# A change to a kernel

A Trainium2 kernel in raw Bass. Each change is traced through the code before it is run; then its result is given, and at the end why.

## The inputs

From the reference program:

~~~python
D_MODEL = 1024
BATCH = 1
SEQ = 512
DEPTH = 1
EPS = 1e-6
CHUNK = 128
SSD_INNER = D_MODEL
SSD_HEADDIM = 64
SSD_HEADS = SSD_INNER // SSD_HEADDIM
SSD_GROUPS = 2
SSD_STATE = 128
SSD_CONV = 4
SSD_CONV_DIM = SSD_INNER + 2 * SSD_GROUPS * SSD_STATE
LRU_WIDTH = D_MODEL
LRU_BLOCKS = 4
LRU_BLOCK = LRU_WIDTH // LRU_BLOCKS
LRU_CONV = 4
LRU_C = 8.0
RET_HEADS = 4
RET_QK_DIM = D_MODEL // (2 * RET_HEADS)
RET_V_DIM = D_MODEL // RET_HEADS
RET_WIDTH = RET_HEADS * RET_V_DIM
ROPE_BASE = 10000.0
FFN_DIM = 3 * D_MODEL
FFN_CONV = 3
N_BRANCHES = 3
IN_SPLITS = (SSD_INNER, SSD_CONV_DIM, SSD_HEADS, LRU_WIDTH, LRU_WIDTH,
             RET_HEADS * RET_QK_DIM, RET_HEADS * RET_QK_DIM, RET_WIDTH, RET_WIDTH,
             N_BRANCHES * D_MODEL)
IN_PROJ_DIM = sum(IN_SPLITS)
DEPTH_2 = 2
N_A_LAYERS = DEPTH_2 // 2
N_B_LAYERS = DEPTH_2 - N_A_LAYERS
D_FF = 2816
FFN_HALF = 0.5
MEM_TOKENS = 256
MEM_HEADS = 4
MEM_HEAD_DIM = 64
MEM_WIDTH = MEM_HEADS * MEM_HEAD_DIM
def setup_inputs(seed=0):
    out = dict(first_inputs(seed))
    for name, value in second_inputs(seed + 1).items():
        if name != "x":
            out[name + "_2"] = value
    return out
def setup_inputs(seed=0):
    import zlib
    import numpy as np
    out = dict(_drawn_inputs(seed))
    spreads = {}
    factors = {'ssd_conv_b': 2.708,
     'ssd_norm': 3.94,
     'lru_b_a': 8.0,
     'lru_b_i': 8.0,
     'norm_ffn': 2.726,
     'ffn_conv_b': 3.8,
     'mem_norm_g_2': 8.0,
     'g_mem_q_2': 8.0,
     'g_mem_k_2': 8.0,
     'g_q_lora_2': 8.0,
     'g_q_nope_2': 8.0,
     'g_q_rope_2': 8.0,
     'kv_norm_g_2': 8.0,
     'g_ckv_2': 8.0,
     'g_k_nope_2': 8.0,
     'g_k_rope_2': 8.0}
    for name, (base, spread) in spreads.items():
        noise = np.random.default_rng([zlib.crc32(name.encode()), seed]).standard_normal(out[name].shape)
        drawn = base * np.exp(spread * noise) if base else spread * noise
        out[name] = __import__('jax').numpy.asarray(drawn.astype(out[name].dtype))
    for name, factor in factors.items():
        out[name] = (out[name] * factor).astype(out[name].dtype)
    return out
~~~

## The kernel

This version passes the check below. Parts that the changes do not touch are left out, as marked.

~~~python
from contextlib import ExitStack
import numpy as np
import concourse.bass as bass
from concourse import mybir
F32 = mybir.dt.float32
F32R = mybir.dt.float32r
I32 = mybir.dt.int32
ALU = mybir.AluOpType
ACT = mybir.ActivationFunctionType
AX = mybir.AxisListType
P = 128
S = 512
D = 1024
DT = D // P
CH = S // P
EPS = 1e-6
KB = 8
RAW, HL = 4, 2
BANKS = 4
AUX = 4
SSD_HEADS, SSD_P, SSD_GROUPS = 16, 64, 2
XBC = 12
LRU_BLOCKS, LRU_C = 4, 8.0
RET_HEADS, RET_DK = 4, 128
# ... lines 25 to 47 left out
        self.n, self.t, self.s, self.panels, self.tiles, self.units = n, t, s, panels, tiles, units
def schedule():
    out, n, t, s = {}, 0, 0, 0
    for name, panels, tiles, units in STAGES:
# ... lines 52 to 54 left out
ST, PANELS = schedule()
# ... lines 56 to 60 left out
def split_count(n):
    return sum(split_by_pool(m) == split_by_pool(n) for m in range(n + 1))
# ... lines 63 to 77 left out
    for rooted, (name, tiles, dim, cols, by_scalar, slots) in enumerate(SMALL_NORMS):
        n = SmallNorm()
        n.tiles, n.dim, n.cols, n.by_scalar, n.heads = tiles, dim, cols, by_scalar, P // dim if dim < P else 1
# ... lines 81 to 113 left out
        self.heads, self.chunks, self.u0, self.t0, self.width, self.scale = heads, chunks, u0, t0, width, scale
# ... lines 115 to 130 left out
        self.sem, self.n, self.reg = sem, 0, None
# ... lines 132 to 141 left out
def build(nc, A, out):
    with ExitStack() as ctx:
        def sb(stack, name, shape, dt=F32):
            return stack.enter_context(nc.sbuf_tensor(name, shape, dt))
        def sem(name):
            return ctx.enter_context(nc.semaphore(name))
# ... lines 148 to 150 left out
        h_hi = sb(ctx, "h_hi", [P, DT, S], F32R)
        h_lo = sb(ctx, "h_lo", [P, DT, S], F32R)
        x = sb(ctx, "x", [P, DT, S])
        stage = sb(ctx, "stage", [P, 2, S])
        tmp = sb(ctx, "tmp", [P, 4, S])
# ... lines 156 to 163 left out
        with ExitStack() as one:
            with ExitStack() as r1:
                xb = sb(r1, "xb", [P, DT, S])
                xb_hi = sb(r1, "xb_hi", [P, DT, S], F32R)
                xb_lo = sb(r1, "xb_lo", [P, DT, S], F32R)
# ... lines 169 to 186 left out
            with ExitStack() as r2:
                br_hi = sb(r2, "br_hi", [P, DT, S], F32R)
                br_lo = sb(r2, "br_lo", [P, DT, S], F32R)
                with ExitStack() as r3:
                    sg = sb(r3, "sg", [P, DT, S])
# ... lines 192 to 241 left out
        ps = ctx.enter_context(nc.psum_tensor("ps", [P, 8, S], F32))
# ... lines 243 to 245 left out
        half_rate, neg_rate, half_bias = small[:, 0:8], small[:, 64:72], (small[:, 48:56], small[:, 56:64])
# ... lines 247 to 249 left out
        states = [[tmp[:, 0], tmp[:, 1]], [tmp[:, 2], tmp[:, 3]], [spare[:, 0], spare[:, 1]]]
        x_squares = [tmp[:, k] for k in range(4)] + [stage[:, k] for k in range(2)] + [acc[:], spare[:, 0]]
        by_token = lambda ap: ap.rearrange("p a (b n) -> p (a b) n", n=MEM)
        mem1_hi, mem1_lo = by_token(h_hi[:, 4:8]), by_token(h_lo[:, 4:8])
        mem_k1, mem_v1 = (spare[:, j].rearrange("p (a n) -> p a n", n=MEM) for j in range(2))
        mem_vt1 = rstd[:].rearrange("p (a n) -> p a n", n=MEM)
        cq_hi, cq_lo = h_hi[:, 0:3], h_lo[:, 0:3]
# ... lines 257 to 261 left out
            def __getitem__(self, at):
                return self.first[:, at[1]] if at[1] < H2 else self.last[:, at[1] - H2]
        gain_loaded = sem("gain_loaded")
# ... lines 265 to 270 stand in the diff
        x_again = [sem(f"x_again{k}") for k in range(DT)]
        side_loaded = sem("side_loaded")
        out_stored = sem("out_stored")
# ... lines 274 to 277 left out
        panel_done = sem("panel_done")
        drained = sem("drained")
        posted = sem("posted")
        conv_done = sem("conv_done")
        dve_step = sem("dve_step")
# ... lines 283 to 302 left out
        grown_done = sem("grown_done")
# ... lines 304 to 331 left out
        mem_att = [
            Attention(mem_sems, MEM_HEADS, 2, 0, 0, all_keys, MEM_D ** -0.5, True, probs, p_tok, (ps[:, 5], ps[:, 6]),
# ... lines 334 to 340 left out
        mla_first = Attention(mla_sems, BESIDE, 1, 0, 0, causal_keys, QK_DIM ** -0.5, False, probs, p_tok,
                              (ps[:, 5], ps[:, 6]), (ps[:, 7],), (ps[:, 4],), 1, 144, lambda t: (h_hi[:, t], h_lo[:, t]))
        mla_rest = Attention(mla_sems, MLA_HEADS - BESIDE, 1, BESIDE * CH, BESIDE, causal_keys, QK_DIM ** -0.5, False, probs,
                             p_tok, (ps[:, 5], ps[:, 6], ps[:, 2], ps[:, 3]), (ps[:, 7], ps[:, 1]),
                             (ps[:, 0], ps[:, 4]), 2, 144, lambda t: (h_hi[:, BESIDE + t], h_lo[:, BESIDE + t]))
        assert mla_first.n == mem_att[1].n
        UNITS = [(of_mla, u) for u in range(mla_first.n) for of_mla in (False, True)]
        TAIL = 7
        IDENT, ONES = mat["ident"], mat["ones"]
        eps_col = small[:, 160:161]
# ... lines 351 to 356 stand in the diff
        GATES = {"f1_in": 12, "s0a_in": 36, "s0b_in": 58, "s1a_in0": 80, "s1a_in": 84, "s1b_in": 102}
        EARLY = {"s0a_in": 3}
        def repeat(eng, name, group, body, steps=None, peel=False, cut=None):
            times = ST[name].tiles // group
            tail = int(ST[name].n + ST[name].panels == PANELS)
# ... lines 362 to 381 left out
        def lo_of(n):
            return lo_by_pool if split_by_pool(n) else lo_ready
        block = ctx.enter_context(nc.Block())
        @block.sync
        def _(sp):
# ... lines 387 to 397 left out
            def load(n, i=None):
                sp.wait_ge(lo_of(n), at(split_count(n), i, RAW))
                src = wst[n + RAW] if i is None else wst[bass.ds(i * RAW + (n + RAW), 1)].rearrange("a p n -> (a p) n")
                sp.dma_start(raw[:, n % RAW], src).then_inc(w_loaded[n % RAW], 16)
# ... lines 402 to 412 left out
        def _(pool):
# ... lines 414 to 426 left out
            pool.wait_ge(posted, ST["br0"].s + 8)
            pool.dma_start(rope_r[:], A["rope_r"]).then_inc(side_loaded, 16)
            pool.wait_ge(side_loaded, 16)
            pool.dma_start(tmp[:], A["ret_decay"]).then_inc(side_loaded, 16)
            pool.wait_ge(side_loaded, 32)
            split_run("retention")
            for c in range(DT):
                pool.wait_ge(posted, ST["br2"].s + c + 1)
                k = c // 2 + RET_HEADS * (c % 2)
                pool.dma_start(x_in[:, k], A["x"][:, k]).then_inc(x_again[k], 16)
            pool.wait_ge(posted, ST["s0a_out"].s + 8)
# ... lines 438 to 441 left out
            pool.wait_ge(posted, ST["s1a_out"].s + 8)
# ... lines 443 to 448 left out
            for t in range(DT):
                pool.wait_ge(posted, last.s + t + 1)
# ... lines 451 to 453 left out
        def _(pe):
# ... lines 455 to 457 left out
            late = [0]
            def three(dst, hi_w, lo_w, hi_x, lo_x, first, last):
                nc.tensor.matmul(dst, hi_w, hi_x, start=first, stop=False)
                nc.tensor.matmul(dst, hi_w, lo_x, start=False, stop=False)
                return nc.tensor.matmul(dst, lo_w, hi_x, start=False, stop=last)
            def blocks(n, k):
                sl = slice(k * P, (k + 1) * P)
                return w_hi[:, n % HL, sl], w_lo[:, n % HL, sl]
            def bank_free(t, i=None, step=0):
                if t >= BANKS:
                    pe.wait_ge(drained, at(t - BANKS + 1, i, step))
            def tile_part(n, t, hi, lo, part, parts, ktiles, i=None, nstep=0, tstep=0, ready=None, cols=S, more=None,
                          between=None):
                pe.wait_ge(lo_of(n), at(split_count(n), i, nstep))
                if part == 0:
                    bank_free(t, i, tstep)
                ks = range(part * KB, min(part * KB + KB, ktiles))
                for k in ks:
                    if between and k == between[0]:
                        between[1]()
                    if ready:
                        pe.wait_ge(ready[0], ready[1](k))
                    if more and more[1](k):
                        pe.wait_ge(more[0], more[1](k))
                    mm = three(bank(t)[:, 0:cols], *blocks(n, k - part * KB), hi[:, k], lo[:, k],
                               k == 0, k == ktiles - 1)
                mm.then_inc(panel_done, 1)
            def gemm(name, hi, lo, ready=None, ktiles=KB, groups=None, after_first=None, more=None,
                     between=None):
                st, parts = ST[name], -(-ktiles // KB)
                def body(i, o):
                    first = i is not None or o == 0
                    for b in range(4):
                        for part in range(parts):
                            start = first and b == 0
                            tile_part(st.n + (4 * o + b) * parts + part, st.t + 4 * o + b, hi, lo, part, parts, ktiles,
                                      i, 4 * parts, 4, ready if start else None, more=more if start else None,
                                      between=between if start else None)
                        if after_first and i is None and o == b == 0:
                            after_first()
                if groups is None:
                    repeat(pe, name, 4, body, peel=after_first is not None)
                for o in groups or ():
                    body(None, o)
            def h_tile(k):
                return hs[0] - DT + k + 1
            def norm_sum(ready, value, cols=S, tiles=DT):
# ... lines 505 to 507 left out
                nc.tensor.matmul(ps[:, AUX, 0:cols], ONES, acc[:, 0:cols], start=True, stop=True).then_inc(ss_done, 1)
                norms[0] += 1
                hs[0] += tiles
            def late_sum(two=False):
                late[0] += DT
                norm_sum(tile_squared, late[0], tiles=0)
                if two:
                    nc.tensor.matmul(ps[:, AUX + 1], ONES, spare[:, 0], start=True, stop=True).then_inc(ss_done, 1)
# ... lines 516 to 538 left out
            def spread_norms(*names):
                for name in names:
# ... lines 541 to 543 left out
                    for c in range(n.cols // P):
                        for head in range(n.heads):
                            rows = slice(P // n.heads * head, P // n.heads * (head + 1))
# ... lines 547 to 567 left out
            def att_start(a, score, tiles):
                pe.wait_ge(aux_used, aux[0])
                pe.wait_ge(rms_done, norms[0])
                pe.wait_ge(drained, tiles)
# ... lines 572 to 595 left out
            def first_sum():
                pe.wait_ge(ones_loaded, 16)
                pe.wait_ge(squares_summed, 1)
                nc.tensor.matmul(ps[:, AUX], ONES, x_squares[0], start=True, stop=True).then_inc(ss_done, 1)
                norms[0] += 1
                hs[0] += DT
            st = ST["lru_x"]
            for j in range(DT):
                tile_part(st.n + j, st.t + j, u_hi, u_lo, 0, 1, KB, ready=(u_ready, lambda k: k + 1) if j == 0 else None,
                          between=(4, first_sum) if j == 2 else None)
            gemm("gate1", h_hi, h_lo, (h_ready, h_tile))
            st, conv0 = ST["lru"], 0
            pe.wait_ge(const_loaded, 32)
            for b in range(LRU_BLOCKS):
                n, t = st.n + 3 * b, st.t + 6 * b
# ... lines 611 to 623 stand in the diff
                st = ST["br1"]
                for j in range(first, last):
                    tile_part(st.n + j, st.t + j, br_hi, br_lo, 0, 1, KB,
                              ready=(posted, lambda k: ST["lru"].s + k + 1) if j == 0 else None)
# ... lines 628 to 670 left out
            def spread(hd):
                if hd >= 2:
                    pe.wait_ge(grown_done, hd - 1)
                sel = ident_r[0:16, hd:hd + 1].to_broadcast([16, P])
                dst = ps[:, 4 + hd % 2]
                nc.tensor.matmul(dst, sel, acs_hi[:], start=True, stop=False)
                nc.tensor.matmul(dst, sel, acs_lo[:], start=False, stop=True).then_inc(bcast_done, 1)
            def y_diag(hd):
                t, rows, feats = y_tile(hd // 2), slice(SSD_P * (hd % 2), SSD_P * (hd % 2) + SSD_P), slice(SSD_P * hd, SSD_P * hd + SSD_P)
                if hd % 2 == 0:
                    bank_free(t)
                pe.wait_ge(m_ready, hd + 1)
                for c in range(CH):
                    mm = nc.tensor.matmul(bank(t)[rows, P * c:P * c + P], xs_tok[:, c, feats],
                                          decay[:, hd % 4, P * c:P * c + P], start=True, stop=True)
                mm.then_inc(y_done, 1)
            def chunk_state(g, c, b):
                k = (CH - 1) * g + c
                pe.wait_ge(weighed, g + 1)
                if k >= 2:
# ... lines 691 to 719 stand in the diff
                if p:
                    y_carried(p - 1)
            y_carried(DT - 1)
            gemm("z", h_hi, h_lo, groups=(0, 1))
            gemm("v", h_hi, h_lo, groups=[0])
            norm_sum(posted, ST["z"].s + 8)
            gemm("v", h_hi, h_lo, groups=[1])
            gemm("br0", br_hi, br_lo, (h_ready, h_tile))
            gemm("qk", h_hi, h_lo)
            for j in range(DT):
                tile_part(ST["g"].n + j, ST["g"].t + j, h_hi, h_lo, 0, 1, KB)
                dst = aux_tile()
                pe.wait_ge(drained, ST["qk"].t + j + 1)
                nc.tensor.matmul(dst, mat["pair_turn"], qk[:, j], start=True, stop=True).then_inc(aux_done, 1)
                dst = aux_tile()
                pe.wait_ge(drained, ST["v"].t + j + 1)
# ... lines 736 to 775 left out
            def memory_turned(drained_to, v_in):
                for j in range(2):
                    pe.wait_ge(drained, drained_to - 1 + j)
# ... lines 779 to 848 left out
            for g in range(3):
                n, t = st.n + g, st.t + 4 * g
                pe.wait_ge(lo_of(n), split_count(n))
# ... lines 852 to 856 left out
                mm.then_inc(panel_done, 1)
# ... lines 858 to 862 left out
            for hd in range(MLA_HEADS):
                t = ST["v_turned"].t + hd
                bank_free(t)
                pe.wait_ge(drained, ST["ukv"].t + 2 * hd + 2)
# ... lines 867 to 873 left out
            for g in range(5):
                n, t = st.n + g, st.t + 2 * g
                pe.wait_ge(lo_of(n), split_count(n))
# ... lines 877 to 880 left out
                mm.then_inc(panel_done, 1)
# ... lines 882 to 895 left out
            pe.wait_ge(drained, ST["wo1"].t)
# ... lines 897 to 928 left out
            gemm("wo1", h_hi, h_lo, (mla_rest.pv_taken, lambda k: min(max(k + 1, MLA_HEADS - 1), MLA_HEADS)),
                 more=(mem_att[1].pv_taken, lambda k: mem_att[1].t0 + k - MLA_HEADS + 1 if k >= MLA_HEADS else 0),
                 groups=(0, 1))
            ffn("s1b", new_x("wo1"), h=(h2_hi, h2_lo), mid=(Joined(mid_hi, h_hi), Joined(mid_lo, h_lo)))
        @block.scalar
        def _(act):
            norms, aux = [0], [0]
            def split(n, i=None, step=0):
                if n >= PANELS:
                    return
                r = n % RAW
                act.wait_ge(w_loaded[r], at(16 * (n // RAW + 1), i, 4 * step))
# ... lines 941 to 949 stand in the diff
                return stage[:, s % 2]
            def gemm(name, dst, func=ACT.Copy, parts=1, groups=None):
                st = ST[name]
                def body(i, o):
                    for b in range(4):
                        for part in range(parts):
                            n = st.n + (4 * o + b) * parts + part
                            split(n + 1, i, 4 * parts)
                        drain(n, st.t + 4 * o + b, dst(4 * o + b, i), i, 4 * parts, 4, func)
                if groups is None:
                    repeat(act, name, 4, body)
                for o in groups or ():
                    body(None, o)
            def to_stage(name):
                return lambda c, i: stage_slot(ST[name].s + c, i, 4)
            def to_pad(name):
                def room(c, i):
                    cv = CV[name] + c
                    if cv >= 2:
                        act.wait_ge(conv_done, at(cv - 1, i, 4))
# ... lines 970 to 976 left out
            def square(name, tile):
                n = NORM[name]
                nc.scalar.activation(tmp[:, n.slots[0], 0:n.cols], tile, ACT.Square).then_inc(act_squared, 1)
            def roots(*names):
                for name in names:
# ... lines 982 to 984 left out
                    nc.scalar.activation(small[:, n.stats], ps[:, AUX + (aux[0] - 1) % 4, 0:n.stats.stop - n.stats.start],
                                         ACT.Sqrt, bias=eps_col, scale=1.0 / n.dim).then_inc(small_rms, 1)
            def memory_root(r):
                aux[0] += 1
                act.wait_ge(aux_done, aux[0])
                nc.scalar.activation(r[:, 0:MEM], ps[:, AUX + (aux[0] - 1) % 4, 0:MEM], ACT.Sqrt, bias=eps_col,
                                     scale=1.0 / D).then_inc(mem_rms, 1)
            def att_copy(a, u):
                w, hd, q = a.width(u), u // a.per_head, P * a.chunks * (u % a.per_head)
                act.wait_ge(a.pt_done, a.u0 + u + 1)
                src = a.turned[u % len(a.turned)][:, 0:a.chunks * w]
                nc.scalar.activation(a.p_tok[:, hd % 2, 0:w // P, q:q + P * a.chunks],
                                     src.rearrange("p (c n) -> p c n", n=P * a.chunks), ACT.Copy).then_inc(a.pt_copied, 1)
            def att_unit(a, u):
# ... lines 999 to 1009 left out
                if u == a.n - 1:
                    for late in range(a.n - a.lag, a.n):
                        att_copy(a, late)
            split(0)
            for k in range(DT):
                act.wait_ge(x_loaded[k], 16)
                nc.scalar.activation(x_squares[k], x[:, k], ACT.Square).then_inc(act_squared, 1)
# ... lines 1017 to 1034 stand in the diff
            act.wait_ge(lam_ready, 1)
            for b in range(LRU_BLOCKS):
                n, t = st.n + 3 * b, st.t + 6 * b
                split(n + 2)
                for m in range(2):
                    j = 2 * b + m
# ... lines 1041 to 1047 stand in the diff
                    nc.scalar.activation(tmp[:, m], tmp[:, m], ACT.Tanh, bias=half_rate[:, j:j + 1],
                                         scale=half_rate[:, j:j + 1]).then_inc(lru_gate, 1)
                split(n + 3)
                for m in range(2):
# ... lines 1052 to 1058 stand in the diff
            pad_of = to_pad("xbc")
            def silu(c, i=None):
                act.wait_ge(conv_done, at(CV["xbc"] + c + 1, i, 4))
                tile = pick(xbc, c, i, 4)
                nc.scalar.activation(tile, tile, ACT.Silu).then_inc(act_done, 1)
            def xbc_body(i, o):
                for b in range(4):
                    c = 4 * o + b
                    split(st.n + c + 1, i, 4)
                    drain(st.n + c, st.t + c, pad_of(c, i), i, 4, 4)
                    if c >= 2:
                        silu(c - 2, i)
            repeat(act, "xbc", 4, xbc_body, peel=True)
            n, t = ST["dt"].n, ST["dt"].t
            split(n + 1)
# ... lines 1074 to 1082 stand in the diff
            act.wait_ge(aux_used, aux[0] - DT)
            nc.scalar.activation(tok[:, 2:4], tok[:, 2:4], ACT.Exp).then_inc(tail_done, 1)
            act.wait_ge(posted, ST["br1"].s + DT)
            def gate_out(j):
                drain(st.n + j, st.t + (j if j < 2 else 2 * j - 1), sg[:, j])
            def pair_out(p):
                dst = stage_slot(st.s + p)
                act.wait_ge(y_done, 2 * p + 2)
                nc.scalar.activation(dst, bank(st.t + (2 + 2 * p if p < DT - 2 else DT + p)), ACT.Copy).then_inc(drained, 1)
                if p + 2 < DT:
                    gate_out(p + 2)
# ... lines 1094 to 1096 left out
            for hd in range(SSD_HEADS):
# ... lines 1098 to 1100 left out
                for c in range(CH):
                    ins = nc.scalar.activation(decay[:, hd % 4, P * c:P * c + P], ps[:, 4 + hd % 2, P * c:P * c + P], ACT.Relu,
                                               bias=acs_tok[:, 16 * c + hd:16 * c + hd + 1], scale=-1.0)
                ins.then_inc(fall_ready, 1)
                act.wait_ge(fall_ready, hd + 1)
                nc.scalar.activation(decay[:, hd % 4], decay[:, hd % 4], ACT.Exp, scale=-1.0).then_inc(decay_done, 1)
                p, rows = hd // 2, slice(SSD_P * (hd % 2), SSD_P * (hd % 2) + SSD_P)
                if p >= 4:
                    act.wait_ge(posted, st.s + p - 3)
# ... lines 1110 to 1118 stand in the diff
                half = sg[:, 4 * o:4 * o + 4]
                if o == 0:
                    nc.scalar.activation(half, half, ACT.Sigmoid).then_inc(gate0_ready, 1)
                else:
                    root()
                gemm("v", lambda c, i: pick(sgl, c, i, 4), groups=[o])
                if o == 1:
                    nc.scalar.activation(half, half, ACT.Sigmoid).then_inc(gate0_ready, 1)
            gemm("br0", to_stage("br0"))
            gemm("qk", lambda c, i: pick(qk, c, i, 4))
            st = ST["g"]
            for j in range(DT):
# ... lines 1131 to 1133 left out
                drain(st.n + j, st.t + j, sgl[:, j], func=ACT.Silu)
            st = ST["ret_y"]
            for hd in range(RET_HEADS):
                split(st.n + 2 * hd + 1)
                for j in range(2):
# ... lines 1139 to 1141 left out
                    nc.scalar.activation(dst, bank(t), ACT.Copy).then_inc(drained, 1)
                for j in range(2):
                    k = 2 * hd + j
                    drain(st.n + k, st.t + 4 * hd + 2 + j, qk[:, hd + 4 * j], func=ACT.Sigmoid)
# ... lines 1146 to 1150 left out
            def gates(name, func, ready, first=None):
                st = ST[name]
                early = EARLY.get(name, 0)
                def body(i, o):
                    for pr in range(2):
# ... lines 1156 to 1162 left out
                        nc.scalar.activation(tmp[:, s % 2], tmp[:, s % 2], func).then_inc(act_done, 1)
                repeat(act, name, 4, body, peel=first is not None)
            gates("f1_in", ACT.Gelu_apprx_tanh,
                  lambda c, i: act.wait_ge(conv_done, at(CV["f1_in"] + c + 1, i, 2)), root)
            gemm("f1_out", to_stage("f1_out"), parts=3)
            def silus(name, first=None):
                gates(name, ACT.Silu, lambda c, i: act.wait_ge(drained, at(ST[name].t + 2 * c + 1, i, 4)), first)
# ... lines 1170 to 1185 left out
            def memory(l, k, v_in, behind=None):
                st = ST[f"mem{l}"]
                for j in range(4):
                    split(st.n + j + 1)
                    if j == 0:
                        act.wait_ge(drained, st.t)
                    drain(st.n + j, st.t + j, k[:, j] if j < 2 else v_in[:, j - 2], cols=MEM)
# ... lines 1193 to 1221 left out
            for g in range(3):
                split(st.n + g + 1)
                if g == 0:
                    act.wait_ge(drained, st.t)
                for m in range(4):
                    hd = 2 * g + m // 2
                    drain(st.n + g, st.t + 4 * g + m, (q_nope if m % 2 else k_nope)[:, hd])
# ... lines 1229 to 1245 left out
            act.wait_ge(drained, st.t - MLA_HEADS)
            squares_of(0)
            for hd in range(MLA_HEADS):
                act.wait_ge(v_turned, hd + 1)
                nc.scalar.activation(v_mla[:, :, P * hd:P * hd + P],
                                     bank(ST["v_turned"].t + hd).rearrange("p (c n) -> p c n", n=P), ACT.Copy)\
                    .then_inc(drained, 1)
            squares_of(1)
            for g in range(5):
                if g:
                    split(st.n + g + 1)
                for m in range(min(2, st.tiles - 2 * g)):
# ... lines 1258 to 1260 left out
                    drain(st.n + g, st.t + k, q_nope[:, k] if k < MLA_HEADS else q_rope[:, k - MLA_HEADS])
                roots_of(g)
                if g == 2:
                    act.wait_ge(drained, st.t + 6)
# ... lines 1265 to 1284 left out
        def _(dve):
# ... lines 1286 to 1288 left out
            def done(ins):
                steps.up(ins)
                dve.wait_ge(dve_step, steps.value())
            def split(n, i=None, step=0):
                if n >= PANELS or split_by_pool(n):
                    return
                dve.wait_ge(hi_ready, at(n + 1, i, step))
                v.tensor_tensor(w_lo[:, n % HL], raw[:, n % RAW], w_hi[:, n % HL].bitcast(F32), ALU.subtract)\
                    .then_inc(lo_ready, 1)
            def halves(hi, lo, src, sem=None):
                done(v.tensor_copy(hi, src))
                ins = v.tensor_tensor(lo, src, hi.bitcast(F32), ALU.subtract)
                if sem is None:
                    done(ins)
                else:
                    ins.then_inc(sem, 1)
# ... lines 1305 to 1320 left out
            def gemm(name, post, nsteps, parts=1, groups=None, before=None):
                st = ST[name]
                def body(i, o):
                    for b in range(4):
                        for part in range(parts):
                            split(st.n + (4 * o + b) * parts + part + 1, i, 4 * parts)
                        if post:
                            drained_tile(st.t + 4 * o + b, i, 4)
                            post(4 * o + b, i)
                        if before:
                            before(4 * o + b)
                if groups is None:
                    repeat(dve, name, 4, body, (steps, 4 * nsteps))
                for o in groups or ():
                    body(None, o)
# ... lines 1336 to 1349 left out
            def scaled(n, t, dst, i=None, step=0, scale=rstd[:]):
                dve.wait_ge(panel_done, at(n + 1, i, step))
                v.tensor_tensor(dst, bank(t), scale, ALU.mult).then_inc(drained, 1)
            def times_gain(hi, lo, src, gain, sem):
# ... lines 1354 to 1392 left out
            def squares(name, *tiles):
                n = NORM[name]
                for j, tile in enumerate(tiles):
                    v.tensor_tensor(tmp[:, n.slots[j], 0:n.cols], tile, tile, ALU.mult).then_inc(sq_ready, 1)
# ... lines 1397 to 1436 left out
            def residual(scale, name, gain, base=None, to=(h_hi, h_lo), old=None):
                st = ST[name]
                def post(c, i):
                    src = stage[:, (st.s + c) % 2]
# ... lines 1441 to 1447 left out
                    if gain is None:
                        ins.then_inc(posted, 1)
# ... lines 1450 to 1470 left out
            for k in range(1, DT):
                dve.wait_ge(act_squared, k + 1)
                ins = v.tensor_tensor(x_squares[0], x_squares[0], x_squares[k], ALU.add)
# ... lines 1474 to 1479 stand in the diff
            def lru_taps(c):
                src, dst = drained_to[c], xb[:, c]
                w = [vcol("lru_conv_w", 8 * k + c) for k in range(4)]
# ... lines 1483 to 1516 stand in the diff
            for g, name in enumerate(("lru_b_a", "lru_b_i")):
                v.tensor_scalar(half_bias[g], vec[:, VCOL[name]:VCOL[name] + 8], 0.5, None, ALU.mult)
            v.tensor_scalar(half_rate, neg, LRU_C / 4, None, ALU.mult)
            v.tensor_scalar(neg_rate, neg, -LRU_C / 2, None, ALU.mult).then_inc(lam_ready, 1)
            done(v.tensor_scalar(small[0:16, 9:10], small[0:16, 8:9], -1.0, None, ALU.mult))
            st, fall = ST["lru"], xb
# ... lines 1523 to 1563 left out
            def br1_tiles(first, last):
                st = ST["br1"]
                for c in range(first, last):
                    split(st.n + c + 1)
                    drained_tile(st.t + c)
                    v.tensor_tensor(x[:, c], sg[:, c], stage[:, (st.s + c) % 2], ALU.mult).then_inc(posted, 1)
# ... lines 1570 to 1573 left out
            for g in range(SSD_GROUPS):
                src = aux_tile()
                v.tensor_tensor(cb[:, g].rearrange("p (c n) -> p c n", n=P), src.rearrange("p (c n) -> p c n", n=P),
                                mat["upper"].unsqueeze(1).to_broadcast([P, CH, P]), ALU.mult).then_inc(aux_used, 1)
            for g in range(SSD_GROUPS):
                src = aux_tile()
                v.tensor_copy(b_tok[:, g], src[:, 0:(CH - 1) * P].rearrange("p (c n) -> p c n", n=P)).then_inc(aux_used, 1)
            src = aux_tile()
            done(v.tensor_copy(dt_tok, src[:, 0:64]))
            v.tensor_copy(acs_tok, src[:, 64:128]).then_inc(aux_used, 1)
            br1_tiles(3, 6)
            src = aux_tile()
            dve.wait_ge(aux_used, aux[0] - 1)
            done(v.tensor_copy(whole_chunk, src[:, 0:64]))
            v.tensor_tensor(tail, whole_chunk, acs_tok, ALU.subtract).then_inc(aux_used, 1)
            br1_tiles(6, 8)
            st = ST["ssd_y"]
            for j in range(DT):
                src = aux_tile()
# ... lines 1593 to 1606 left out
            def carry(g, c, b):
                dve.wait_ge(state_done, (CH - 1) * g + c + 1)
                if c == 0:
                    v.tensor_copy(states[0][g], ps[:, b]).then_inc(state_taken, 1)
                    return
                dve.wait_ge(state_taken, (CH - 1) * g + c)
                done(v.tensor_tensor(by_head(states[c][g]), by_head(states[c - 1][g]),
                                     per_head(whole_chunk[:, 16 * c + 8 * g:16 * c + 8 * g + 8]), ALU.mult))
                v.tensor_tensor(states[c][g], states[c][g], ps[:, b], ALU.add).then_inc(state_taken, 1)
            def pair_in(p):
# ... lines 1617 to 1623 stand in the diff
                v.tensor_tensor(y[:, P:S], y[:, P:S], late, ALU.add).then_inc(posted, 1)
            def masked(hd):
                dve.wait_ge(decay_done, hd + 1)
                v.tensor_tensor(decay[:, hd % 4], decay[:, hd % 4], cb[:, hd * SSD_GROUPS // SSD_HEADS], ALU.mult)\
# ... lines 1628 to 1630 left out
            carry(0, 0, 6)
            carry(0, 1, 7)
            masked(1)
            carry(0, 2, 6)
# ... lines 1635 to 1644 stand in the diff
            def gate_z(c, i):
                y = pick(xbc, c, i, 4)
                done(v.tensor_tensor(y, y, stage[:, (ST["z"].s + c) % 2], ALU.mult))
                square_sum(y, posted)
            def next_branch(name, split_out=False, gate=lambda c, i: pick(sg, c, i, 4)):
                def post(c, i):
                    part, m = tmp[:, 2 + c % 2], pick(x, c, i, 4)
                    done(v.tensor_tensor(part, gate(c, i), stage[:, (ST[name].s + c) % 2], ALU.mult))
                    ins = v.tensor_tensor(m, m, part, ALU.add)
# ... lines 1654 to 1656 left out
                    else:
                        ins.then_inc(posted, 1)
# ... lines 1659 to 1668 left out
            for j in range(DT):
                split(ST["g"].n + j + 1)
                turned = aux_tile()
                scale = 1.0 if j < RET_HEADS else RET_DK ** -0.5
# ... lines 1673 to 1675 left out
                v.tensor_tensor(q, q, turned, ALU.add).then_inc(aux_used, 1)
                src = aux_tile()
                v.tensor_copy(v_tok[:, :, P * j:P * j + P], src.rearrange("p (c n) -> p c n", n=P)).then_inc(aux_used, 1)
# ... lines 1679 to 1742 left out
            def unnormed(c, i):
# ... lines 1744 to 1749 left out
                v.tensor_tensor(spare[:, 0], spare[:, 0], z, ALU.add).then_inc(tile_squared, 1)
# ... lines 1751 to 1786 left out
            def memory_rms(r):
                aux[0] += 1
                dve.wait_ge(mem_rms, 1 if r is not rstd else 2)
# ... lines 1790 to 1797 left out
            def memory_values(v_by_token):
                for j in range(2):
                    src = aux_tile()
# ... lines 1801 to 2048 left out
    I = {k: np.asarray(a) for k, a in inputs.items()}
# ... lines 2050 to 2053 left out
        I[name] = np.concatenate([I[name].reshape(-1), np.zeros(P - SSD_HEADS, np.float32)])
    for name in ("g_mem_q_2", "g_mem_k_2", "g_q_rope_2", "g_k_rope_2"):
        I[name] = np.repeat(I[name].reshape(-1, 1, 64), 2, 1)
# ... lines 2057 to 2069 left out
~~~

## The check

Each version is built for the chip and then run in the instruction-level simulator with its race detector on. The run must end, and the outputs must be finite and agree with the reference within bounds. A version can fail by a data race, a semaphore race, a deadlock, NaN or inf, wrong values, a read of memory that it has not written, or a refusal by the build. The simulator fills memory that was never written with NaN and refuses most reads of bytes that still belong to an earlier tile.

## Change 1, to the kernel above

~~~diff
--- before.py
+++ after.py
@@ -265,6 +265,8 @@
         ones_loaded = sem("ones_loaded")
         const_loaded = sem("const_loaded")
         u_ready = sem("u_ready")
+        taps_done = sem("taps_done")
+        xb_cast = sem("xb_cast")
         squares_summed = sem("squares_summed")
         x_loaded = [sem(f"x_loaded{k}") for k in range(DT)]
         w_loaded = [sem(f"w_loaded{r}") for r in range(RAW)]
@@ -351,6 +353,8 @@
         whole = [(5, 0), (6, 0), (7, 0), (6, WIDTH[1])]
         def bank(t):
             return ps[:, t % BANKS]
+        def lru_bank(b, m):
+            return ps[:, AUX + m] if m < 4 else ps[:, (2 * b + m) % BANKS]
         def vcol(name, c, i=None, step=0):
             return col(vec, VCOL[name] + c, i, step)
         CV = {"lru_x": 0, "xbc": 8, "f1_in": 20}
@@ -611,13 +615,18 @@
                 pe.wait_ge(lo_of(n), split_count(n))
                 pe.wait_ge(conv_done, conv0 + 2 * b + 2)
                 for m in range(4):
-                    bank_free(t + m)
+                    if b:
+                        pe.wait_ge(drained, t + m - 5)
                     for k in range(2):
-                        mm = three(bank(t + m), *blocks(n, 2 * m + k), xb_hi[:, 2 * b + k], xb_lo[:, 2 * b + k],
+                        mm = three(lru_bank(b, m), *blocks(n, 2 * m + k), xb_hi[:, 2 * b + k], xb_lo[:, 2 * b + k],
                                    k == 0, k == 1)
                 mm.then_inc(panel_done, 1)
                 for j in range(2):
-                    tile_part(n + 1 + j, t + 4 + j, h_hi, h_lo, 0, 1, KB)
+                    pe.wait_ge(lo_of(n + 1 + j), split_count(n + 1 + j))
+                    pe.wait_ge(drained, t + j - 7 if b >= 2 else st.t)
+                    for k in range(KB):
+                        mm = three(lru_bank(b, 4 + j), *blocks(n + 1 + j, k), h_hi[:, k], h_lo[:, k], k == 0, k == KB - 1)
+                    mm.then_inc(panel_done, 1)
             gemm("xbc", h_hi, h_lo)
             tile_part(ST["dt"].n, ST["dt"].t, h_hi, h_lo, 0, 1, KB)
             def br1_tiles(first, last):
@@ -691,29 +700,35 @@
                     pe.wait_ge(state_taken, k - 1 if g == 0 else k)
                 nc.tensor.matmul(ps[:, b], b_tok[:, g, c], xw_tok[:, c, S * g:S * g + S], start=True, stop=True)\
                     .then_inc(state_done, 1)
+            def carried_bank(p):
+                return 6 + p % 2 if p >= 4 else 6
             def y_carried(p):
                 g = p // 4
                 pe.wait_ge(state_taken, (CH - 1) * (g + 1))
-                if p:
+                if p >= 5:
+                    pe.wait_ge(posted, st.s + p - 1)
+                elif p:
                     pe.wait_ge(posted, st.s + p)
                 for c in range(1, CH):
-                    mm = nc.tensor.matmul(ps[:, 6, P * c:P * c + P], states[c - 1][g][:, P * (p % 4):P * (p % 4) + P],
+                    mm = nc.tensor.matmul(ps[:, carried_bank(p), P * c:P * c + P], states[c - 1][g][:, P * (p % 4):P * (p % 4) + P],
                                           xbc[:, 10 + g, P * c:P * c + P], start=True, stop=True)
                 mm.then_inc(carried, 1)
             spread(0)
             spread(1)
             chunk_state(0, 0, 6)
             chunk_state(0, 1, 7)
+            spread(2)
+            spread(3)
             for p in range(DT):
-                if p + 1 < DT:
-                    spread(2 * p + 2)
+                if p + 2 < DT:
+                    spread(2 * p + 4)
                 y_diag(2 * p)
                 if p == 0:
                     chunk_state(0, 2, 6)
                 if p + 2 < DT:
                     gate_tile(p + 2)
-                if p + 1 < DT:
-                    spread(2 * p + 3)
+                if p + 2 < DT:
+                    spread(2 * p + 5)
                 y_diag(2 * p + 1)
                 if 1 <= p <= 3:
                     chunk_state(1, p - 1, 7)
@@ -941,9 +956,10 @@
                 if n >= HL:
                     act.wait_ge(panel_done, at(n - HL + 1, i, step))
                 nc.scalar.activation(w_hi[:, n % HL], raw[:, r], ACT.Copy).then_inc(hi_ready, 1)
-            def drain(n, t, dst, i=None, step=0, tstep=0, func=ACT.Copy, rows=slice(0, P), cols=S, bias=0.0, scale=1.0):
+            def drain(n, t, dst, i=None, step=0, tstep=0, func=ACT.Copy, rows=slice(0, P), cols=S, bias=0.0, scale=1.0, src=None):
                 act.wait_ge(panel_done, at(n + 1, i, step))
-                nc.scalar.activation(dst, bank(t)[rows, 0:cols], func, bias=bias, scale=scale).then_inc(drained, 1)
+                src = bank(t) if src is None else src
+                nc.scalar.activation(dst, src[rows, 0:cols], func, bias=bias, scale=scale).then_inc(drained, 1)
             def stage_slot(s, i=None, step=0):
                 if s >= 2:
                     act.wait_ge(posted, at(s - 1, i, step))
@@ -1017,18 +1033,23 @@
             split(1)
             split(2)
             act.wait_ge(consts_ready, 1)
+            split(3)
             root()
             nc.scalar.activation(small[0:16, 8:9], vcol("ssd_a_log", 0)[0:16], ACT.Exp).then_inc(sp_exp, 1)
             act.wait_ge(sp_in, 1)
             nc.scalar.activation(small[:, 24:32], small[:, 24:32], ACT.Exp).then_inc(sp_exp, 1)
-            for n in range(2, ST["lru_x"].panels):
-                split(n + 1)
+            for n in range(4, ST["lru_x"].panels + 1):
+                split(n)
             st = ST["gate1"]
             for j in range(DT):
                 split(st.n + j + 1)
-                if j == 0:
+                act.wait_ge(taps_done, j + 1)
+                nc.scalar.activation(xb_hi[:, j], xb[:, j], ACT.Copy).then_inc(xb_cast, 1)
+                if j == 1:
                     act.wait_ge(drained, st.t)
-                drain(st.n + j, st.t + j, sg[:, j], func=ACT.Sigmoid)
+                if j:
+                    drain(st.n + j - 1, st.t + j - 1, sg[:, j - 1], func=ACT.Sigmoid)
+            drain(st.n + DT - 1, st.t + DT - 1, sg[:, DT - 1], func=ACT.Sigmoid)
             st = ST["lru"]
             split(st.n + 1)
             act.wait_ge(conv_done, DT)
@@ -1041,7 +1062,8 @@
                     if b:
                         act.wait_ge(posted, st.s + 2 * b - 1 + m)
                     for g in range(2):
-                        drain(n, t + 2 * m + g, tmp[:, m + 2 * g], func=ACT.Tanh, bias=half_bias[g][:, j:j + 1], scale=0.5)
+                        drain(n, t + 2 * m + g, tmp[:, m + 2 * g], func=ACT.Tanh, bias=half_bias[g][:, j:j + 1], scale=0.5,
+                              src=lru_bank(b, 2 * m + g))
                     act.wait_ge(drained, t + 2 * m + 1)
                     nc.scalar.activation((acc, rstd)[m][:], tmp[:, m], ACT.Exp, bias=neg_rate[:, j:j + 1],
                                          scale=neg_rate[:, j:j + 1])
@@ -1052,7 +1074,8 @@
                     act.wait_ge(lru_gate, 4 * b + m + 1)
                     nc.scalar.activation(spare[:, m], tmp[:, m], ACT.Sqrt, scale=0.25).then_inc(lru_gate, 1)
                 for j in range(2):
-                    drain(n + 1 + j, t + 4 + j, stage_slot(st.s + 2 * b + j), func=ACT.Gelu_apprx_tanh)
+                    drain(n + 1 + j, t + 4 + j, stage_slot(st.s + 2 * b + j), func=ACT.Gelu_apprx_tanh,
+                          src=lru_bank(b, 4 + j))
                 if b + 1 < LRU_BLOCKS:
                     split(n + 4)
             st = ST["xbc"]
@@ -1074,9 +1097,14 @@
             silu(XBC - 2)
             silu(XBC - 1)
             drain(n, t, decay[0:16, 0], func=ACT.Identity, rows=slice(0, 16), bias=vcol("ssd_dt_bias", 0)[0:16])
+            split(n + 2)
             act.wait_ge(sp_in, 2)
             nc.scalar.activation(decay[0:16, 1], decay[0:16, 1], ACT.Exp).then_inc(sp_exp, 1)
-            gemm("br1", to_stage("br1"))
+            st = ST["br1"]
+            for j in range(DT):
+                if j:
+                    split(st.n + j + 1)
+                drain(st.n + j, st.t + j, stage_slot(st.s + j))
             st = ST["ssd_y"]
             aux[0] += 4 + 2 + DT
             split(st.n + 1)
@@ -1110,9 +1138,10 @@
                 nc.scalar.activation(grown[p % 4][rows, P:S], ps[rows, 4 + hd % 2, P:S], ACT.Exp).then_inc(grown_done, 1)
                 if hd % 2 and hd // 2 < DT - 2:
                     split(st.n + hd // 2 + 3)
-                elif hd % 2 == 0 and hd:
-                    pair_out(hd // 2 - 1)
-            pair_out(SSD_HEADS // 2 - 1)
+                elif hd % 2 == 0 and hd >= 4:
+                    pair_out(hd // 2 - 2)
+            pair_out(DT - 2)
+            pair_out(DT - 1)
             gemm("z", to_stage("z"), ACT.Silu)
             act.wait_ge(drained, st.t + st.tiles)
             for o in range(2):
@@ -1474,6 +1503,7 @@
                 if k < DT - 1:
                     done(ins)
             ins.then_inc(squares_summed, 1)
+            split(3)
             reciprocal_root()
             st = ST["lru_x"]
             drained_to = [acc[:], cpad[:, 0, 4:], cpad[:, 1, 4:], stage[:, 0], stage[:, 1], spare[:, 0], spare[:, 1], tmp[:, 0]]
@@ -1483,34 +1513,38 @@
                 done(v.tensor_scalar(dst, src, w[3], vcol("lru_conv_b", c), ALU.mult, ALU.add))
                 for back in range(1, 4):
                     later = dst[:, back:]
-                    done(v.scalar_tensor_tensor(out=later, in0=src[:, 0:S - back], scalar=w[3 - back], in1=later,
-                                                op0=ALU.mult, op1=ALU.add))
-            def lru_halves(c):
-                halves(xb_hi[:, c], xb_lo[:, c], xb[:, c], conv_done)
+                    ins = v.scalar_tensor_tensor(out=later, in0=src[:, 0:S - back], scalar=w[3 - back], in1=later,
+                                                 op0=ALU.mult, op1=ALU.add)
+                    if back < 3:
+                        done(ins)
+                ins.then_inc(taps_done, 1)
+            def lru_low(c):
+                dve.wait_ge(xb_cast, c + 1)
+                v.tensor_tensor(xb_lo[:, c], xb[:, c], xb_hi[:, c].bitcast(F32), ALU.subtract).then_inc(conv_done, 1)
             def mix_tile(k):
                 normalise(x, lambda k: vcol("norm_mix", k), h_hi, h_lo, (k,))
             for c in range(DT):
                 scaled(st.n + c, st.t + c, drained_to[c])
                 if c < 4:
                     mix_tile(2 * c)
-                elif c > 4:
-                    lru_halves(c - 5)
-                if c != 3:
-                    split(st.n + c + (3 if c < 3 else 2))
+                split(st.n + c + 4)
                 if c < 4:
                     mix_tile(2 * c + 1)
                 else:
                     dve.wait_ge(drained, st.t + c - 3)
                     lru_taps(c - 4)
+                    if c > 4:
+                        lru_low(c - 5)
             st = ST["gate1"]
-            for j in range(DT):
-                if j < 5:
-                    lru_halves(3 + j)
-                if j < DT - 1:
-                    split(st.n + j + 2)
+            for j in range(5):
                 if j < 4:
                     dve.wait_ge(drained, ST["lru_x"].t + 5 + j)
                     lru_taps(4 + j)
+                if j < 3:
+                    split(st.n + j + 4)
+                lru_low(3 + j)
+            for j in range(3, 5):
+                split(st.n + j + 4)
             dve.wait_ge(sp_exp, 2)
             log1p_twice(neg, z, w)
             done(v.scalar_tensor_tensor(out=neg, in0=lam, scalar=0.0, in1=neg, op0=ALU.max, op1=ALU.add))
@@ -1617,7 +1651,7 @@
                 y, late = xbc[:, p], grown[p % 4][:, P:S]
                 dve.wait_ge(carried, p + 1)
                 dve.wait_ge(grown_done, 2 * p + 2)
-                done(v.tensor_tensor(late, late, ps[:, 6, P:S], ALU.mult))
+                done(v.tensor_tensor(late, late, ps[:, 6 + p % 2 if p >= 4 else 6, P:S], ALU.mult))
                 drained_tile(st.t + (2 + 2 * p if p < DT - 2 else DT + p))
                 done(v.scalar_tensor_tensor(out=y, in0=y, scalar=vcol("ssd_d", p), in1=stage[:, (st.s + p) % 2],
                                             op0=ALU.mult, op1=ALU.add))
@@ -1635,10 +1669,11 @@
             weigh(1)
             for hd in range(2, SSD_HEADS):
                 masked(hd)
-                if hd % 2 == 0 and hd >= 4:
-                    if hd <= 8:
-                        carry(1, hd // 2 - 2, 7)
-                    pair_in(hd // 2 - 2)
+                if hd % 2 == 0 and 6 <= hd <= 10:
+                    carry(1, hd // 2 - 3, 7)
+                if hd % 2 == 0 and hd >= 6:
+                    pair_in(hd // 2 - 3)
+            pair_in(DT - 3)
             pair_in(DT - 2)
             pair_in(DT - 1)
             clear_acc()
~~~

### Trace

1. The hunks in order.
- `taps_done`, `xb_cast`: two new semaphores.
- `lru_bank(b, m)`: banks 4..7 for m<4, else `(2b+m)%4`.
- PE lru: new drained waits and banks.
- PE ssd_y: `carried_bank` 6 or 7, new posted waits, `spread` one pair earlier.
- ACT `drain`: gains `src`.
- ACT start: `split(3)` before `root()`, loop 4..8. The casts into `xb_hi` move to ACT, and the gate1 drains lag by one tile.
- ACT lru: drains use `lru_bank`.
- ACT br1: `split(n + 2)` is hoisted and the loop is written out.
- ACT ssd_y: `pair_out` one pair later.
- DVE start: `split(3)` early, `split(c+4)`, `lru_low` replaces `lru_halves`.
- DVE ssd_y: bank for `late`; carry and `pair_in` one pair later.

2. Are all low halves still split once, in order? Old DVE calls: 3,4,5 for c=0..2, 6..9 for c=4..7, 10..16 in gate1. New: 3, then 4..11, then 12,13,14, then 15,16. The set is identical. ACT: 0,1,2,3, then 4..8, then 9..16 in gate1, also complete.

3. Can the early `split(3)` lock? ACT waits `panel_done` 2, so PE must finish panels 0 and 1. These come before `first_sum`, which sits in tile 2. DVE reaches `split(3)` after incrementing `squares_summed`, so PE passes `first_sum` and ACT's `root()` gets its sum. `consts_ready` is raised on unseen lines, but the old `root()` already stood behind it, and no increment is printed between the two DVE calls.

4. First phase on DVE. At c, `split(c+4)` needs PE through panel c+2, whose bank wait is at most drained c-1; `scaled` has already given c+1. At c=7, `split(11)` needs ACT's j=2. ACT at j=1 waits taps_done 2 (given at c=5) and drained 8 (given by `scaled` at c=7, before the split), then drains tile 8. PE tile 9 needs drained 6. This moves.

5. Cast handshake. At c=5, `lru_low(0)` needs xb_cast 1: ACT j=0 needs taps_done 1, from c=4. At c=7, `lru_low(2)` needs cast 3; ACT j=2 needs taps_done 3, from c=6. In gate1, j=0 gives taps 5, and `split(12)` matches ACT j=3, whose taps_done 4 came at c=7. At j=2, `split(14)` meets ACT j=5: panel 12 has its low half from j=0, and bank 0 is free once tile 8 is drained (count 9). At j=4, `lru_low(7)` needs ACT j=7, which does `split(16)` behind panel 14; `split(14)` already ran at j=2. The last two splits then release panel 15 for ACT's final drain. No cycle.

6. Data of the cast. The last tap has no `done`, but ACT waits `taps_done` and DVE reads xb only after `xb_cast`. The same-engine read-after-write needs a semaphore, and this chain supplies it. PE waits `conv_done` 2b+2, each increment coming from `lru_low` after the cast. Could `xb_hi` alias `u_hi`? That alias is unseen; the old code wrote `xb_hi[:,0]` at c=5 behind only panel_done 6, with panels 6 and 7 still to read u, and ACT's write falls in the same stretch.

7. LRU banks; st.t=16. For b≥1, `drained >= t+m-5` means tile t-6+m, the previous user of bank 4+m, has been drained. For m=4,5: b=0 uses banks 0,1 and b=1 banks 2,3, both behind drained 16, meaning all of gate1. b=2 waits 21+j, covering tiles 20 and 21. b=3 waits 27+j, covering tiles 26 and 27. Bank 4 at b=0 was last read by `root()`, which precedes the h tiles.

8. What about xbc, which still uses `bank_free`? Tile 40, bank 0: last user is tile 32, wait 37. Tile 42, bank 2: last user is tile 38, wait 39. Tile 43, bank 3: tile 39, wait 40. All are covered. Later aux use of banks 4..7 follows these waits on PE, after tiles 34..37 are drained.

9. ACT lru order: `split(n+3)` needs panel n+1 done. Besides its low half, whose splits stand earlier on ACT and DVE, that panel waits only on drains of gate1 or earlier blocks, so no cycle arises.

10. br1: `split(n + 2)` with n=dt.n is br1's second panel. It needs panel_done dt.n+1, already met by the preceding `drain`. The loop then splits from +2 up.

11. Spread runs ahead. `spread(2)` waits grown_done 1, `spread(3)` 2, `spread(4)` 3: each frees the same-parity bank. ACT may now reach head 4 before both y_diags of pair 0, so slot `decay[hd % 4]` must be guarded. The guard would lie in the three hidden lines at the loop's top. Head 4 must be allowed by y_done 1, and PE issues `y_diag(0)` before `spread(5)`.

12. Lock test with that guard. Order on PE at p=1: `spread(6)` needs head 4, which follows ACT's `split(st.n+4)` at head 3, which needs gate 2's panel, issued at p=0. At p=3, `spread(10)` needs head 8: y_done 5, and posted st.s+1, from `pair_in(0)` at DVE hd=6. That needs carried 1 (end of PE p=1) and `pair_out(0)` at ACT hd=4. At p=5, `spread(14)` needs head 12: posted st.s+3 from `pair_in(2)` at hd=10, carried 3 at the end of p=3. All present.

13. Chunk states: PE `chunk_state(1,1,7)` at p=2 waits state_taken 4, given by DVE hd=6 after decay_done 7; head 6's broadcast was issued at p=1. `chunk_state(1,2,7)` at p=3 waits 5, from hd=8, whose broadcast was at p=2. `y_carried(4)` needs 6, from hd=10.

14. Y tile banks. ACT drains in index order: gates 0,1, y0, g2, y1, g3 and so on. y4 (index 10) waits count 7 from `pair_out(2)` at hd=8; y6 (14) waits 11 from `pair_out(4)` at hd=12; y7 (15) waits 12. The last calls `pair_out(6)` and `pair_out(7)` wait posted +5 and +6, from `pair_in(4)` at hd=14 and `pair_in(5)`.

15. Carried banks: p=4 in bank 6 waits posted +4, so `pair_in(3)` has read it. p=5 in bank 7 waits state_taken 6, so the last carry has read bank 7. p=6 waits +5 and p=7 waits +6, matching `pair_in(4)` and `pair_in(5)`. DVE's `6 + p % 2 if p >= 4 else 6` agrees. `pair_in` runs 0..4 in the loop, then 5,6,7.

16. Weighing: no printed line fails. The riskiest new access is ACT's early write of `decay[:, hd % 4]`, whose guard is hidden. Among printed accesses it is PE's write of bank 7 in `y_carried(5)`, closed by `pe.wait_ge(state_taken, (CH - 1) * (g + 1))`. The forecast is a pass, with some doubt left for unseen aliases.

Verdict before the run: it passes the check (chance of passing: 82 in 100).

### Result

The version passed the check. It also gave the right result on a Trainium2 chip.

## Why change 1 passed

A near version failed with a data race:

~~~text
PsumBankConflict: PSUM bank conflict (core 0): PE WRITE(ps) and the earlier DVE READ(ps) both use PSUM bank 6, partitions 0-31, and nothing orders them: the earlier instruction is DVE instruction #380 and engine PE is only synchronized with DVE instructions through #378.
Prior Instruction I-14936 : DVE TensorTensor wait:S[grown_done]>=8 out=[dt.float32@cpad_set+648:[[1032, 128], [1, 384]]] in=[dt.float32@cpad_set+648:[[1032, 128], [1, 384]], dt.float32@ps_set+3200:[[4096, 128], [1, 384]]] op=AluOpType.mult  update:S[dve_step]++1
[cut]
~~~

From that version to this one:

~~~diff
--- before.py
+++ after.py
@@ -706,5 +706,5 @@
                 g = p // 4
                 pe.wait_ge(state_taken, (CH - 1) * (g + 1))
-                if p >= 4:
+                if p >= 5:
                     pe.wait_ge(posted, st.s + p - 1)
                 elif p:
~~~

The easiest place to break is the reuse of PSUM bank 6 between pair 3 and pair 4. `carried_bank(p)` gives 6 for every p up to 4, then 7, 6, 7. `y_carried(4)` therefore overwrites the bank that `pair_in(3)` reads through `late`. With `if p >= 5`, p=4 falls to `elif p` and waits `posted` for `st.s + 4`. That value comes from the last add of `pair_in(3)`, after its read.

The near version's `if p >= 4` made p=4 wait only for `st.s + 3`, the end of `pair_in(2)`. Its message names a DVE multiply waiting `S[grown_done]>=8`, which is 2p+2 for p=3, reading `ps` from element 3200 = 6*512+128. The PE instruction is cut from the message, but the one line that differs changes only the wait of `y_carried(4)`, so it is a matmul of that call.

From p=5 the one-pair-shorter wait is enough, because the banks alternate. p=6 waits `st.s + 5`, so `pair_in(4)` has read bank 6. p=7 waits `st.s + 6`, so `pair_in(5)` has read bank 7. p=5 enters bank 7 behind `state_taken` 6, the last `carry`.

The message gives the deciding rule: nothing may leave a PE write and a DVE read of one bank and the same partitions unordered. The Trainium skill's PSUM page agrees and calls it a hardware error.

The trace in hindsight. The forecast was right. Step 15 decided it: "p=4 in bank 6 waits posted +4, so `pair_in(3)` has read it", the wait that the near version lacked. Step 16 ranked the write of bank 7 in `y_carried(5)` as the riskiest printed access; the near run broke at bank 6 in `y_carried(4)` instead.

Step 6 is false in "ACT's write falls in the same stretch". In gate1, j=0, `split(9)` first waits `panel_done` 8, so all eight lru_x panels have ended before the first cast; the old write stood behind 6.

Steps 11 and 12 rested on a hidden guard for `decay[:, hd % 4]`, and step 3 partly on unseen lines. The simulator pass reports no race there; the chip run gave right values. The other counts recompute.

To carry over. When a single PSUM bank becomes an alternating pair partway through a loop, list each trip's bank and its last reader. At the switch, the first trip that still reuses the old bank needs the full wait; only later trips can use the wait that is one step shorter.
